# A change to a kernel

A Trainium2 kernel in Tile. Each change is traced through the code before it is run; then its result is given, and at the end why.

## The inputs

From the reference program:

~~~python
D_MODEL = 1024
BATCH = 1
SEQ = 512
DEPTH = 1
GRID_W = 64
CTX_LEN = 256
EPS = 1e-6
N_MOD = 6
GDN_HEADS = 8
GDN_DK = 128
GDN_DV = 128
GDN_CONV = 5
GDN_CHUNK = 64
DT_MIN = 0.001
DT_MAX = 0.1
GDN_QKV_W = GDN_HEADS * (2 * GDN_DK + GDN_DV)
MLA_HEADS = 8
MLA_Q_LORA = 384
MLA_KV_LORA = 256
MLA_NOPE = 128
MLA_ROPE = 64
MLA_V = 128
MLA_QK = MLA_NOPE + MLA_ROPE
Q_BLOCK = 128
ROPE_THETA = 10000.0
ROPE_AXIS = MLA_ROPE // 2
ROPE_FREQS = ROPE_AXIS // 2
D_FF = 4 * D_MODEL
N_BRANCH = 2
IN_SPLITS = (GDN_QKV_W, GDN_HEADS * GDN_DV, 2 * GDN_HEADS, 2 * GDN_HEADS,
             MLA_Q_LORA, MLA_KV_LORA, MLA_ROPE, N_BRANCH * D_MODEL)
IN_COLS = sum(IN_SPLITS)
kernel_name = 'hybrid_gdn_mla_dit_layer'
_drawn_inputs = setup_inputs
def setup_inputs(seed: int = 0) -> dict:
    key = jax.random.key(seed)
    ks = jax.random.split(key, 24)
    D = D_MODEL
    def nrm(k, shape, scale):
        return jax.random.normal(k, shape, jnp.float32) * scale
    def gain(k, n):
        return 1.0 + nrm(k, (DEPTH, n), 0.02)
    dt = jnp.exp(jax.random.uniform(ks[9], (DEPTH, 2, GDN_HEADS), jnp.float32,
                                    minval=math.log(DT_MIN), maxval=math.log(DT_MAX)))
    return {
        'x': nrm(ks[0], (BATCH, SEQ, D), 1.0),
        'c': nrm(ks[1], (BATCH, D), 1.0),
        'ctx': nrm(ks[2], (BATCH, CTX_LEN, D), 1.0),
        'c_ctx': nrm(ks[3], (D,), 1.0),
        'w_mod': nrm(ks[4], (DEPTH, D, N_MOD * D), D ** -0.5),
        'b_mod': nrm(ks[5], (DEPTH, N_MOD * D), 0.01),
        'norm_attn': gain(ks[6], D),
        'norm_mlp': gain(ks[7], D),
        'w_in': nrm(ks[8], (DEPTH, D, IN_COLS), D ** -0.5),
        'conv_qkv': nrm(ks[10], (DEPTH, GDN_CONV, GDN_QKV_W), GDN_CONV ** -0.5),
        'gdn_a_log': jnp.log(jax.random.uniform(ks[11], (DEPTH, 2, GDN_HEADS), jnp.float32, minval=1.0, maxval=16.0)),
        'gdn_dt_bias': dt + jnp.log(-jnp.expm1(-dt)),
        'gdn_out_norm': gain(ks[12], GDN_DV),
        'mla_q_a_norm': gain(ks[13], MLA_Q_LORA),
        'mla_kv_a_norm': gain(ks[14], MLA_KV_LORA),
        'w_uq': nrm(ks[15], (DEPTH, MLA_Q_LORA, MLA_HEADS * MLA_QK), MLA_Q_LORA ** -0.5),
        'w_ukv': nrm(ks[16], (DEPTH, MLA_KV_LORA, MLA_HEADS * (MLA_NOPE + MLA_V)), MLA_KV_LORA ** -0.5),
        'q_norm': gain(ks[17], MLA_QK),
        'k_norm': gain(ks[18], MLA_QK),
        'w_branch_gdn': nrm(ks[19], (DEPTH, GDN_HEADS * GDN_DV, D), (GDN_HEADS * GDN_DV) ** -0.5),
        'w_branch_mla': nrm(ks[20], (DEPTH, MLA_HEADS * MLA_V, D), (MLA_HEADS * MLA_V) ** -0.5),
        'w_out': nrm(ks[21], (DEPTH, D, D), D ** -0.5),
        'w_mlp_in': nrm(ks[22], (DEPTH, D, D_FF), D ** -0.5),
        'w_mlp_out': nrm(ks[23], (DEPTH, D_FF, D), 0.5 * D_FF ** -0.5),
    }
def setup_inputs(seed=0):
    import zlib
    import numpy as np
    out = dict(_drawn_inputs(seed))
    spreads = {}
    factors = {'b_mod': 4.212,
     'norm_attn': 7.325,
     'norm_mlp': 21.55,
     'gdn_out_norm': 24.088,
     'mla_q_a_norm': 8.0,
     'mla_kv_a_norm': 23.646,
     'q_norm': 8.0,
     'k_norm': 8.0}
    for name, (base, spread) in spreads.items():
        noise = np.random.default_rng([zlib.crc32(name.encode()), seed]).standard_normal(out[name].shape)
        drawn = base * np.exp(spread * noise) if base else spread * noise
        out[name] = jnp.asarray(drawn.astype(out[name].dtype))
    for name, factor in factors.items():
        out[name] = (out[name] * factor).astype(out[name].dtype)
    return out
~~~

## The kernel

This version passes the check below. Parts that the changes do not touch are left out, as marked.

~~~python
from contextlib import ExitStack
import concourse.bass as bass
import concourse.tile as tile
from concourse import mybir
from concourse._compat import with_exitstack
F32 = mybir.dt.float32
F32R = mybir.dt.float32r
AF = mybir.ActivationFunctionType
ALU = mybir.AluOpType
AX = mybir.AxisListType
PSUM = bass.MemoryType.PSUM
DRAM = bass.MemoryType.DRAM
P = 128
LOW = 1000000
AHEAD = 100
KT = 8
NL = 512
NC = 256
NT = NL + NC
H = 8
EPS = 1e-6
NE = 32
KEEP = 4
# ... lines 24 to 28 left out
def _masks():
# ... lines 30 to 38 left out
    parts = {
# ... lines 40 to 57 left out
    res = []
# ... lines 59 to 73 left out
def tile_layer(ctx, tc, I, out, stop=None, dbg=None):
# ... lines 75 to 79 left out
    def bc(ap, shape):
        return ap.to_broadcast(shape)
    cst = ctx.enter_context(tc.tile_pool(name="cst", bufs=1, reuse_waits="tile"))
    wp = ctx.enter_context(tc.tile_pool(name="wp", bufs=2, reuse_waits="tile", side="right"))
    ps = ctx.enter_context(tc.tile_pool(name="ps", bufs=1, reuse_waits="tile", space=PSUM))
    dr = ctx.enter_context(tc.tile_pool(name="dr", bufs=1, space=DRAM))
    banks = {"d": 2, "t": 1, "p": 2, "c": 2, "e": 1}
    def bank(tag):
        return ps.tile([P, 512], F32, tag=tag, name=tag, bufs=banks[tag])
    def v4(t):
        return t.rearrange("p (a b) -> p a b", b=128)
    hpool = tc.tile_pool(name="hp", bufs=1, reuse_waits="tile", side="right")
    hp = hpool.__enter__()
    hTh = hp.tile([P, KT, NL], F32R, name="hTh")
    hTl = hp.tile([P, KT, NL], F32R, name="hTl")
    cTh = hp.tile([P, KT, NC], F32R, name="cTh")
    cTl = hp.tile([P, KT, NC], F32R, name="cTl")
    stpool = tc.tile_pool(name="st", bufs=1, reuse_waits="tile")
    st = stpool.__enter__()
    xt = st.tile([P, KT, NL], F32, name="xt")
    ct = st.tile([P, KT, NC], F32, name="ct")
    epool = tc.tile_pool(name="ep", bufs=1, reuse_waits="tile", side="right")
    ep = epool.__enter__()
    mk = cst.tile([P, I["masks"].shape[1]], F32, name="mk")
    mk2 = ep.tile([P, I["early"].shape[1]], F32, name="mk2")
# ... lines 105 to 107 left out
    ident = M("ident")
    ncol = P + sum(w for _, w in SMALL)
    nc.sync.dma_start(mk[:, 0:ncol], I["masks"][:, 0:ncol])
    for k in range(0, KT, 2):
        nc.sync.dma_start(xt[:, k:k + 2, :], I["xT"][:, k:k + 2, :])
    ccol = M("cc").rearrange("p (k r) -> p k r", r=2)
    bmod, nattn, nmlp, alog, dtb, onorm, qan, kvan = (
# ... lines 115 to 119 left out
    expt = cst.tile([P, 2, 16], F32, name="expt")
    pool.memset(expt[:, 0, :], -0.5)
    pool.memset(expt[:, 1, :], 0.5)
    onesf = cst.tile([P, P], F32, name="onesf")
    pool.memset(onesf, 1.0)
    def power(out_ap, in_ap, n, half):
        e = expt[:, 1 if half else 0, 0:n]
        pool.tensor_tensor(out_ap, in_ap, e, ALU.pow)
    convh = cst.tile([P, 24, 5], F32, name="convh")
    act.mul(convh, conv, 0.5)
    onh = cst.tile([P, 1], F32, name="onh")
    act.mul(onh, onorm, 0.5)
    def ahead():
        return tc.high_priority(offset=AHEAD)
# ... lines 134 to 140 stand in the diff
            wf = wp.tile([P, WN], F32, tag="wf", name="wf", bufs=4)[:, :step * n]
            if keep is None:
# ... lines 143 to 150 stand in the diff
            res += [(wh[:, n * i:n * i + n], wl[:, n * i:n * i + n]) for i in range(step)]
        return res
    def mm3(po, lh, ll, rh, rl, first, last):
        pe.matmul(po, lh, rh, start=first, stop=False)
        pe.matmul(po, lh, rl, start=False, stop=False)
        pe.matmul(po, ll, rh, start=False, stop=last)
    def split_sb(full, hi, lo):
        act.copy(hi, full)
        dve.tensor_tensor(lo, full, f32(hi), ALU.subtract)
    sil = cst.tile([P, KT, 32], F32, name="sil")
    pool.memset(sil, 0.0)
    th = cst.tile([P, KT, 2], F32, name="th")
    act.activation(th, ccol, AF.Tanh, scale=0.5)
    chalf = cst.tile([P, KT, 2], F32, name="chalf")
    dve.tensor_scalar(chalf, ccol, 0.5, None, op0=ALU.mult)
    dve.scalar_tensor_tensor(sil[:, :, 0:2], th, 1.0, chalf, ALU.add, ALU.mult)
    mcol = cst.tile([P, 6, KT, 2], F32, name="mcol")
    def strips(po, ws, kt):
        for j, w in enumerate(ws):
            pe.matmul(po[32 * j:32 * j + 32, :], sil[:, kt, :], w, start=(kt == 0), stop=(kt == KT - 1),
                      skip_group_check=True)
    def gemv_step(q, acc, kt, ws):
        n = 1024 // len(ws)
        sc = sil[:, kt, 0:1]
        for i, w in enumerate(ws):
            c = slice(n * i, n * i + n)
            nc.sync.dma_start(w, I["w_mod"][q - 2, kt][:, c])
            if kt == 0:
                dve.tensor_scalar(acc[:, c], w, sc, None, op0=ALU.mult)
            else:
                dve.scalar_tensor_tensor(acc[:, c], w, sc, acc[:, c], ALU.mult, ALU.add)
    def gemv_end(q, acc, tag):
        pt = bank(tag)[:, 0:8]
        for j in range(8):
            pe.matmul(pt[:, j:j + 1], acc[:, 128 * j:128 * j + 128], onesf[:, 0:1], start=True, stop=True)
        dve.tensor_tensor(mcol[:, q, :, 0], pt, bmod[:, 8 * q:8 * q + 8], ALU.add)
    amod = cst.tile([P, KT, 2], F32, name="amod")
    amlp = cst.tile([P, KT, 1], F32, name="amlp")
# ... lines 189 to 233 stand in the diff
        nb = n // P
        pss = bank(tag)
        sacc = st.tile([P, n], F32, tag=f"acc{r}", name="acc")
        act.activation(sacc, t[:, 0, :], AF.Square)
        for kt in range(1, KT):
            sq = st.tile([P, NL], F32, tag="sq", name="sq", bufs=2)[:, :n]
            act.activation(sq, t[:, kt, :], AF.Square)
            dve.tensor_tensor(sacc, sacc, sq, ALU.add)
        for b in range(nb):
            pe.matmul(pss[:, b:b + 1], sacc[:, 128 * b:128 * b + 128], onesf[:, 0:1], start=True, stop=True)
        var = st.tile([P, 4], F32, tag="var", name="var", bufs=2)[:, :nb]
        rs = st.tile([P, 4], F32, tag="rs", name="rs", bufs=2)[:, :nb]
        dve.tensor_scalar(var, pss[:, 0:nb], 1.0 / 1024, EPS, op0=ALU.mult, op1=ALU.add)
        power(rs, var, nb, False)
        dg = st.tile([P, 4, P], F32, tag="dg", name="dg", bufs=2)[:, :nb, :]
        dve.tensor_tensor(dg, bc(ident.unsqueeze(1), [P, nb, P]), bc(rs.unsqueeze(2), [P, nb, P]), ALU.mult)
        po = bank(tag)[:, :n]
        for b in range(nb):
            pe.matmul(po[:, 128 * b:128 * b + 128], onesf, dg[:, b, :], start=True, stop=True)
        rb = st.tile([P, n], F32, tag=f"acc{r}", name="rb")
        act.copy(rb, po)
# ... lines 255 to 261 stand in the diff
            wm = wmp.tile([P, 2, 512], F32, tag="wm", name="wm")
            nc.sync.dma_start(wm, I["w_mod0"][qf, k2 // 2])
            for i in range(2):
                strips(po, [wm[:, i, 128 * j:128 * j + 128] for j in range(4)], k2 + i)
        rows = st.tile([P, P], F32, tag="rows", name="rows")
        act.copy(rows, po)
        pt = bank("c")[:, 0:128]
        pe.transpose(pt, rows, ident)
        dve.tensor_tensor(mcol[:, 0:2, qf::4, :], pt.rearrange("p (q j r) -> p q j r", q=2, j=2)[:, :, :, 0:2],
                          bc(bmod[:, 0:16].rearrange("p (q k) -> p q k", q=2)[:, :, qf::4].unsqueeze(3), [P, 2, 2, 2]),
                          ALU.add)
        dve.scalar_tensor_tensor(amod[:, qf::4, :], mcol[:, 1, qf::4, :], 1.0,
                                 bc(nattn[:, qf::4].unsqueeze(2), [P, 2, 2]), ALU.add, ALU.mult)
    def modulate(kt, t, n, rb, hh, hl, r):
        u = st.tile([P, n], F32, tag=f"full{r}", name="full", bufs=2)
        sh = mcol[:, 0, kt, r:r + 1]
        dve.scalar_tensor_tensor(u, t[:, kt, :], amod[:, kt, r:r + 1], rb, ALU.mult, ALU.mult)
        act.activation(hh[:, kt, :], u, AF.Identity, bias=sh)
        dve.scalar_tensor_tensor(hl[:, kt, :], u, sh, f32(hh[:, kt, :]), ALU.add, ALU.subtract)
    for qf in range(4):
# ... lines 282 to 312 stand in the diff
    ekd = cst.tile([P, 6, 2, 8], F32, name="ekd")
    egl = cst.tile([P, 6, 2, 8], F32, name="egl")
    ghi = cst.tile([P, 6, 16], F32R, name="ghi")
    glo = cst.tile([P, 6, 16], F32R, name="glo")
    with tc.tile_pool(name="gt", bufs=1, reuse_waits="tile", side="right") as gt:
        bf = beta.rearrange("p a d h -> p a (d h)")
        act.activation(bf, lg[:, :, 0:16], AF.Exp, scale=-1.0)
        dve.tensor_scalar(bf, bf, 1.0, None, op0=ALU.add)
        dve.reciprocal(bf, bf)
# ... lines 322 to 324 left out
        dve.tensor_tensor(dx, lg[:, :, 16:32], bc(dtb.unsqueeze(1), [P, 6, 16]), ALU.add)
# ... lines 326 to 328 left out
        act.activation(e, ab, AF.Exp, scale=-1.0)
# ... lines 330 to 341 left out
        g = gt.tile([P, 6, 16], F32, name="g")
        dve.scalar_tensor_tensor(g, dx, 0.0, ln, ALU.max, ALU.add)
        dve.scalar_tensor_tensor(g, g, -1.0, bc(ea.unsqueeze(1), [P, 6, 16]), ALU.mult, ALU.mult)
        split_sb(g, ghi, glo)
        gf = g.rearrange("p a b -> p (a b)")
        for n, dst in ((("le", "ge"), egc), (("gt", "lt"), ekd), (("ones", "ones"), egl)):
            for d in range(2):
                po = bank("c")[:, :96]
# ... lines 350 to 359 stand in the diff
    rope(nc, natw, krd[:, 2:6, 0, :], kw[:, 2:6, :], ropec, ropes)
# ... lines 361 to 373 stand in the diff
    gp = gpool.__enter__()
    gxpool = tc.tile_pool(name="gx", bufs=1, reuse_waits="tile")
    gx = gxpool.__enter__()
    gypool = tc.tile_pool(name="gy", bufs=1, reuse_waits="tile")
    gy = gypool.__enter__()
    def project(chunk, with_ctx):
        pl = bank("d")
        pc = bank("d")[:, :NC] if with_ctx else None
        for k0 in (0, 4):
            for kt in range(k0, k0 + 4):
                mm3(pl, *chunk[kt], hTh[:, kt, :], hTl[:, kt, :], kt == 0, kt == KT - 1)
            if with_ctx:
                for kt in range(k0, k0 + 4):
                    mm3(pc, *chunk[kt], cTh[:, kt, :], cTl[:, kt, :], kt == 0, kt == KT - 1)
        return pl, pc
    def convolve(pl, pc, ch, dst, nctx):
        raw = gx.tile([P, NT], F32, tag="raw", name="raw")
        for src, o, L in ((pl, nctx, NL), (pc, 0, NC)):
            if src is None:
                continue
            act.copy(raw[:, o:o + L], src)
            src = raw[:, o:o + L]
            act.activation(dst[:, o:o + L], src, AF.Identity, scale=convh[:, ch, 2:3])
            for i in (0, 1, 3, 4):
                s = i - 2
                a, z = max(0, -s), L - max(0, s)
                dve.scalar_tensor_tensor(dst[:, o + a:o + z], src[:, a + s:z + s], convh[:, ch, i:i + 1],
                                         dst[:, o + a:o + z], ALU.mult, ALU.add)
        n = nctx + NL
        tt = raw[:, :n]
        act.activation(tt, dst, AF.Tanh)
        dve.scalar_tensor_tensor(dst, tt, 1.0, dst, ALU.add, ALU.mult)
    def transposes(src, nb, tag):
        res = []
        b = 0
        while b < nb:
            n = min(4, nb - b)
            t = bank(tag)
            for q in range(n):
                pe.transpose(t[:, 128 * q:128 * q + 128], src[:, 128 * (b + q):128 * (b + q) + 128], ident)
# ... lines 414 to 420 stand in the diff
        vn = gp.tile([P, 2, 6, P], F32, tag="vn", name="vn", bufs=2)
        ssq = gp.tile([P, 2, 6], F32, tag="ssq", name="ssq", bufs=2)
        ssk = gp.tile([P, 2, 6], F32, tag="ssk", name="ssk", bufs=2)
        nk = gp.tile([P, 2, 6], F32, tag="nk", name="nk", bufs=2)
        r2 = gp.tile([P, 2, 6], F32, tag="r2", name="r2", bufs=2)
# ... lines 426 to 432 stand in the diff
                for q in range(n):
                    act.activation(junk, kn[:, h, b + q, :], AF.Square, accum_out=ssk[:, h, b + q:b + q + 1])
            dve.tensor_scalar(ssk[:, h, :], ssk[:, h, :], EPS, None, op0=ALU.add)
            power(nk[:, h, :], ssk[:, h, :], 6, True)
            dve.reciprocal(r2[:, h, :], ssk[:, h, :])
        res = (kT, qT, kn, vn, ssq, ssk, nk, r2)
        gram = gdn_gram(pr, res)
        for h in range(2):
            hd = 2 * pr + h
            vT = gx.tile([P, NT], F32, tag="vT", name="vT")
            pl, pc = project(wchunk(I["w_qkv"][16 + hd], eng=pool), True)
            convolve(pl, pc, 16 + hd, vT, NC)
            for t, b, n in transposes(vT, 6, "t"):
                for q in range(n):
                    act.activation(vn[:, h, b + q, :], t[:, 128 * q:128 * q + 128], AF.Copy,
                                   scale=nk[:, h, b + q:b + q + 1])
        for h in range(2):
            hd = 2 * pr + h
            pl, _ = project(wchunk(I["w_qkv"][hd], eng=pool), False)
            convolve(pl, None, hd, qT[:, h, :], 0)
            for t, b, n in transposes(qT[:, h, :], 4, "t"):
                for q in range(n):
                    act.activation(junk, t[:, 128 * q:128 * q + 128], AF.Square,
                                   accum_out=ssq[:, h, b + q:b + q + 1])
        return res, gram
    def flat(t):
        return t.rearrange("p a b -> p (a b)")
    def gdn_gram(pr, ops):
        kT, qT, kn, vn, ssq, ssk, nk, r2 = ops
        h0 = 2 * pr
        br2 = gp.tile([P, 6, 2, 2], F32, tag="br2", name="br2", bufs=2)
        bkd = gp.tile([P, 6, 2, 2], F32, tag="bkd", name="bkd", bufs=2)
        sA = gx.tile([P, 6, 2, 2], F32, tag="sA", name="sA")
        dve.tensor_tensor(br2, beta[:, :, :, h0:h0 + 2],
                          bc(r2.rearrange("p h b -> p b h").unsqueeze(2), [P, 6, 2, 2]), ALU.mult)
# ... lines 468 to 470 left out
        A = gp.tile([P, 12, P], F32, tag="A", name="A", bufs=2)
        QK = gp.tile([P, 8, P], F32, tag="QK", name="QK", bufs=2)
# ... lines 473 to 515 left out
    def gdn_prep(pr, ops, gram):
        kT, qT, kn, vn, ssq, ssk, nk, r2 = ops
        A, QK, br2, bkd, dA = gram
# ... lines 519 to 613 left out
    def gdn_chain(pr, ops, prep):
        kT, qT, kn, vn, ssq, ssk, nk, r2 = ops
# ... lines 616 to 619 left out
        order = ([0, 1, 2, 3, 4, 5], [1, 0, 5, 4, 3, 2])
# ... lines 621 to 631 left out
        D = range(2)
        HH = range(2)
        for step in range(6):
            bs = [order[d][step] for d in D]
# ... lines 636 to 710 left out
    def gdn_out(pr, res):
        ob, ssq = res
        h0 = 2 * pr
        so = gp.tile([P, 2, 4], F32, tag="so", name="so")
        junk = gp.tile([P, 2, P], F32, tag="y", name="y", bufs=2)[:, 0, :]
        rq = gp.tile([P, 2, 4], F32, tag="rq", name="rq")
        f = gp.tile([P, 2, 4], F32, tag="f", name="f")
        for h in range(2):
            for b in range(4):
                act.activation(junk, ob[:, h, b, :], AF.Square, accum_out=so[:, h, b:b + 1])
        dve.tensor_scalar(rq, ssq[:, :, 0:4], EPS, 128.0, op0=ALU.add, op1=ALU.mult)
        dve.reciprocal(rq, rq)
        dve.tensor_tensor(f, so, rq, ALU.mult)
        dve.tensor_scalar(f, f, 1.0 / 128, EPS, op0=ALU.mult, op1=ALU.add)
        dve.reciprocal(f, f)
        dve.tensor_tensor(f, f, rq, ALU.mult)
        power(so.rearrange("p a b -> p (a b)"), f.rearrange("p a b -> p (a b)"), 8, True)
        for h in range(2):
            hd = h0 + h
# ... lines 730 to 732 left out
            tz = gp.tile([P, NL], F32, tag="sz", name="sz")
            act.dma_start(tz, d_z[hd])
            dve.scalar_tensor_tensor(tz, t, onh, tz, ALU.mult, ALU.mult)
            act.dma_start(d_y[:, hd, :], tz)
    def gate_chunk(i):
        pz, _ = project(wchunk(I["w_gate"][i], eng=pool), False)
        tz = gy.tile([P, NL], F32, tag="tanh", name="tg")
        act.activation(tz, pz, AF.Tanh, scale=0.5)
        nc.sync.dma_start(d_gate[i], tz)
    def z_chunk(hd):
        pz, _ = project(wchunk(I["w_z"][hd], eng=pool), False)
        tz = gy.tile([P, NL], F32, tag="tanh", name="tz")
# ... lines 745 to 759 stand in the diff
        fill(0)
    gdn_out(0, gdn_chain(0, ops0, prep0))
    prep1 = gdn_prep(1, ops1, gram1)
    ops2, gram2 = gdn_in(2)
    with low():
        fill(1)
    gdn_out(1, gdn_chain(1, ops1, prep1))
    prep2 = gdn_prep(2, ops2, gram2)
    ops3, gram3 = gdn_in(3)
# ... lines 769 to 772 left out
    gypool.__exit__(None, None, None)
    gxpool.__exit__(None, None, None)
    hpool.__exit__(None, None, None)
    res3 = gdn_chain(3, ops3, prep3)
    lpool = tc.tile_pool(name="lp", bufs=1, reuse_waits="tile", side="right")
    lp = lpool.__enter__()
    rows = lp.tile([P, 896], F32, name="rows")
    nc.sync.dma_start(rows, I["rows"])
# ... lines 781 to 785 left out
    act.copy(onesr, onesf)
    cqh = lp.tile([P, 3, NL], F32R, name="cqh")
    cql = lp.tile([P, 3, NL], F32R, name="cql")
    ckh = lp.tile([P, 2, NT], F32R, name="ckh")
    ckl = lp.tile([P, 2, NT], F32R, name="ckl")
    mrpool = tc.tile_pool(name="mr", bufs=1, reuse_waits="tile", side="right")
    mr = mrpool.__enter__()
    krx = lp.tile([P, NT], F32R, name="krx")
    for src, th_, tl_, nk, w in ((d_cq, cqh, cql, 3, 128), (d_kv, ckh, ckl, 2, 256)):
        for c0 in range(0, src.shape[2], w):
            c = slice(c0, c0 + w)
# ... lines 797 to 802 stand in the diff
    act.copy(krx, raw)
    dve.tensor_tensor(krx[64:128], raw[64:128], f32(krx[64:128]), ALU.subtract)
    ym = [gp.tile([P, 2, NL], F32, tag=t, name="ym", bufs=2) for t in ("qT", "qT", "QK", "QK")]
    mpool = tc.tile_pool(name="mp", bufs=1, reuse_waits="tile")
    mp = mpool.__enter__()
    def split_ps(src, hi, lo):
        act.copy(hi, src)
        dve.tensor_tensor(lo, src, f32(hi), ALU.subtract)
    turn = [0]
    def pbank(pr):
        turn[0] += 1
        return bank("tece"[turn[0] % 4] if pr else "tdd"[turn[0] % 3])
    def queries(pr):
        uk = wchunk(I["w_uq"][pr], 3, 384)
        qn = mr.tile([P, 1536], F32, tag="qn", name="qn").rearrange("p (a h n) -> p a h n", a=4, h=2)
        ssq = mr.tile([P, 4, 2], F32, tag="ssq", name="ssq")
        junk = mr.tile([P, 256], F32, tag="rsw", name="junk")
        for b in range(4):
            po = pbank(pr)[:, :384]
            c = slice(128 * b, 128 * b + 128)
            for k in range(3):
                mm3(po, cqh[:, k, c], cql[:, k, c], *uk[k], k == 0, k == 2)
            for h in range(2):
                act.activation(junk[:, :192], po[:, 192 * h:192 * h + 192], AF.Square, accum_out=ssq[:, b, h:h + 1])
# ... lines 827 to 833 stand in the diff
            rope(nc, mr, qr[:, h, :, 0, :], qn[:, :, h, 128:192], ropec, ropes)
            act.copy(qr[:, h, :, 1, :], qr[:, h, :, 0, :])
        return qn, qr, sc
    def operands(pr, h, qs, late=False):
        qn, qr, sc = qs
        uk = wchunk(I["w_ukv"][2 * pr + h], 2, 256)
        kn = mr.tile([P, 6, P], F32, tag="kn", name="kn", bufs=2)
        v2 = gp.tile([P, 2, 6, P], F32R, tag="A", name="v2", bufs=2)
        ssk = mr.tile([P, 6], F32, tag="ssk", name="ssk", bufs=2)
        rk = mr.tile([P, 6], F32, tag="rk", name="rk", bufs=2)
        junk = mr.tile([P, 128], F32, tag="junk", name="junk2")
        for b2 in range(3):
            po = pbank(pr or late).rearrange("p (a n) -> p a n", a=2)
            for bb in range(2):
                c = slice(256 * b2 + 128 * bb, 256 * b2 + 128 * bb + 128)
                for k in range(2):
                    mm3(po[:, bb], ckh[:, k, c], ckl[:, k, c], *uk[k], k == 0, k == 1)
            bs = slice(2 * b2, 2 * b2 + 2)
            for bb in range(2):
                act.activation(junk, po[:, bb, 0:128], AF.Square, accum_out=ssk[:, 2 * b2 + bb:2 * b2 + bb + 1])
            split_ps(po[:, :, 128:256], v2[:, 0, bs, :], v2[:, 1, bs, :])
            dve.tensor_tensor(kn[:, bs, :], po[:, :, 0:128], bc(krow[:, 0:128].unsqueeze(1), [P, 2, P]), ALU.mult)
        dve.tensor_tensor(ssk, ssk, sskr, ALU.add)
        dve.tensor_scalar(ssk, ssk, 1.0 / 192, EPS, op0=ALU.mult, op1=ALU.add)
        power(rk, ssk, 6, False)
        dgs = []
        rks = [mr.tile([P, 6], F32R, tag=t, name="rkr", bufs=2) for t in ("rkh", "rkl")]
        split_sb(rk, *rks)
        for rr, tag in zip(rks, ("dg", "dgl")):
            dg = mr.tile([P, 6, P], F32R, tag=tag, name="dg")
            pool.tensor_tensor(dg, bc(ident.unsqueeze(1), [P, 6, P]), bc(f32(rr).unsqueeze(2), [P, 6, P]), ALU.mult)
            dgs.append(dg.rearrange("p a b -> p (a b)"))
# ... lines 866 to 877 left out
        kh = mp.tile([P, NT], F32R, tag="kh", name="kh", bufs=2)
        kl = mp.tile([P, NT], F32R, tag="kl", name="kl", bufs=2)
        for b0, n in ((0, 4), (4, 2)):
            c = slice(128 * b0, 128 * (b0 + n))
            t = pbank(pr or late)[:, :128 * n]
            for b in range(n):
                pe.transpose(t[:, 128 * b:128 * b + 128], kn[:, b0 + b, :], ident)
            split_ps(t, kh[:, c], kl[:, c])
        rkb = mp.tile([P, NT], F32, tag="rkb", name="rkb", bufs=2)
        for b0, n in ((0, 4), (4, 2)):
            t = pbank(pr or late)[:, :128 * n]
            for i, dg in enumerate(dgs):
                pe.matmul(t, onesr, dg[:, 128 * b0:128 * (b0 + n)], start=(i == 0), stop=(i == 1))
            act.copy(rkb[:, 128 * b0:128 * (b0 + n)], t)
        return qh, ql, qrh, qrl, kh, kl, rkb, v2[:, 0], v2[:, 1], sc
    def attention(pr, h, ops):
        qh, ql, qrh, qrl, kh, kl, rkb, vh, vl, sc = ops
        for q2 in range(2):
            pth = gp.tile([P, 6, 256], F32R, tag="kT", name="pth", bufs=2)
            ptl = gp.tile([P, 6, 256], F32R, tag="kn", name="ptl", bufs=2)
            for qq in range(2):
                qb = 2 * q2 + qq
                c = slice(128 * qb, 128 * qb + 128)
                mx = mp.tile([P, 4], F32, tag="mx", name="mx", bufs=3)
                pr_ = gp.tile([P, 2, NT], F32, tag="vn", name="pp", bufs=2)
                sx = pr_[:, 1, :]
                pr_ = pr_[:, 0, :]
                for kk in range(2):
                    s = bank("d")[:, :384]
                    ks = slice(384 * kk, 384 * kk + 384)
                    mm3(s, qh[:, c], ql[:, c], kh[:, ks], kl[:, ks], True, False)
                    pe.matmul(s, qrh[:, c], krx[:, ks], start=False, stop=False)
                    pe.matmul(s, qrl[:, c], krx[:, ks], start=False, stop=True)
                    dve.tensor_tensor_reduce(sx[:, ks], s, rkb[:, ks], 1.0, mx[:, 0:1] if kk else -3.0e38,
                                             ALU.mult, ALU.max, accum_out=mx[:, kk:kk + 1])
                dve.scalar_tensor_tensor(mx[:, 3:4], mx[:, 1:2], -1.0, sc[:, qb, h:h + 1], ALU.mult, ALU.mult)
# ... lines 914 to 920 stand in the diff
                        pe.transpose(t[:, 128 * b:128 * b + 128], pr_[:, 128 * (b0 + b):128 * (b0 + b) + 128], ident)
                    tv = t.rearrange("p (a b) -> p a b", b=128)
                    split_ps(tv, pth[:, b0:b0 + 3, 128 * qq:128 * qq + 128], ptl[:, b0:b0 + 3, 128 * qq:128 * qq + 128])
            po = bank("p")[:, :256]
            for b in range(6):
                mm3(po, vh[:, b, :], vl[:, b, :], pth[:, b, :], ptl[:, b, :], b == 0, b == 5)
            act.copy(ym[pr][:, h, 256 * q2:256 * q2 + 256], po)
    qs = queries(0)
# ... lines 929 to 957 left out
    ygpool = tc.tile_pool(name="yg", bufs=1, reuse_waits="tile", side="right")
    yg = ygpool.__enter__()
    ytpool = tc.tile_pool(name="yt", bufs=1, reuse_waits="tile", side="right")
# ... lines 961 to 964 left out
    mgpool = tc.tile_pool(name="mg1", bufs=1, reuse_waits="tile", side="right")
# ... lines 966 to 975 left out
        po = bank("d")
        for kt in range(KT):
# ... lines 978 to 982 left out
    x1pool = tc.tile_pool(name="x1p", bufs=1, reuse_waits="tile")
# ... lines 984 to 987 left out
    yspool = tc.tile_pool(name="ysp", bufs=1, reuse_waits="tile")
# ... lines 989 to 991 left out
    mgp = tc.tile_pool(name="mg", bufs=1, reuse_waits="tile")
# ... lines 993 to 1001 left out
        po = bank("d")
        for kt in range(KT):
# ... lines 1004 to 1019 left out
    acc = mg.tile([P, NL], F32, name="acc")
# ... lines 1021 to 1025 left out
        po = bank("d")[:, 0:c.stop - c.start]
        for kt in range(KT):
            mm3(po, *w[kt], rh[:, kt, c], rl[:, kt, c], kt == 0, kt == KT - 1)
        return po
    def residual(ot, w, c):
        po = product(w, ysh, ysl, c)
# ... lines 1032 to 1034 left out
        else:
            sq = mg.tile([P, NL], F32, tag="gt", name="sq", bufs=2)[:, c]
            act.activation(sq, x1[:, ot, c], AF.Square)
            dve.tensor_tensor(acc[:, c], acc[:, c], sq, ALU.add)
    def statistics(i, c):
        pss = bank("c")
# ... lines 1041 to 1043 left out
        var = mg.tile([P, 2], F32, tag="var", name="var", bufs=2)
        rs = mg.tile([P, 2], F32, tag="rs", name="rs", bufs=2)
        dve.tensor_scalar(var, pss[:, 0:2], 1.0 / 1024, EPS, op0=ALU.mult, op1=ALU.add)
        power(rs, var, 2, False)
        dg = mg.tile([P, 2, P], F32, tag="dg", name="dg", bufs=2)
# ... lines 1049 to 1054 left out
        for kt in range(KT):
# ... lines 1056 to 1076 left out
    ws = [wchunk(I["w_out"][ot], keep=wk) for ot in range(KT - KEEP, KT)]
# ... lines 1078 to 1088 left out
    with tc.tile_pool(name="ml", bufs=1, reuse_waits="tile") as ml:
# ... lines 1090 to 1094 left out
        for qt in range(4):
            ah, al = [], []
            if qt == 0:
                ws = [wchunk(I["w_mi"][f], keep=wk) for f in range(KEEP)]
                for f in range(KEEP):
                    ah.append(ml.tile([P, NL], F32R, tag="ah", name="ah", bufs=16))
                    al.append(ml.tile([P, NL], F32R, tag="al", name="al", bufs=16))
                for c, tags in zip(halves, ("ddpp", "cctd")):
                    pos = [bank(t)[:, 0:NC] for t in tags]
# ... lines 1104 to 1110 left out
            for f in range(len(ah), 8):
# ... lines 1112 to 1115 left out
                ah.append(ml.tile([P, NL], F32R, tag="ah", name="ah", bufs=16))
                al.append(ml.tile([P, NL], F32R, tag="al", name="al", bufs=16))
# ... lines 1118 to 1123 left out
            for ot in range(KT):
# ... lines 1125 to 1131 left out
                if qt == 3 and out is not None:
                    act.dma_start(out[:, ot, :], x1[:, ot, :])
    ygpool.__exit__(None, None, None)
    x1pool.__exit__(None, None, None)
def rope(nc, tp, dst, src, c, s):
    dve = nc.vector
    sw = tp.tile([P, 4, 64], F32, tag="rsw", name="rsw")
    s4 = src.rearrange("p b (a h f) -> p b a h f", a=2, h=2)
# ... lines 1140 to 1143 left out
    dve.tensor_tensor(dst, src, c, ALU.mult)
    dve.tensor_tensor(dst, dst, sw, ALU.add)
def layout(inputs):
    import numpy as np
    c_ = np.ascontiguousarray
    g = {k: np.asarray(v) for k, v in inputs.items()}
    def col(a):
        return c_(a.reshape(-1, P).T)
    def chunks(w):
        k, n = w.shape
        return c_(w.reshape(k // P, P, n // P, P).transpose(2, 1, 0, 3))
    def kpn(w):
        k, n = w.shape
        return w.reshape(k // P, P, n).transpose(1, 0, 2)
    def rep(a):
        return c_(np.broadcast_to(a.reshape(1, -1), (P, a.size)))
    w_in = g["w_in"][0]
    A = {}
    A["xT"] = c_(kpn(g["x"][0].T))
    A["cxT"] = c_(kpn(g["ctx"][0].T))
    wm = g["w_mod"][0].reshape(KT, P, 6, 1024)
    A["w_mod0"] = c_(wm[:, :, 0:2].reshape(4, 2, P, 2, 2, 4, P).transpose(5, 0, 2, 1, 3, 4, 6).reshape(4, 4, P, 2, 512))
# ... lines 1166 to 1172 stand in the diff
    A["w_bg"] = chunks(g["w_branch_gdn"][0])
    A["w_bm"] = chunks(g["w_branch_mla"][0])
    A["w_out"] = chunks(g["w_out"][0])
    A["w_mi"] = chunks(g["w_mlp_in"][0])
    A["w_mo"] = c_(chunks(g["w_mlp_out"][0]).reshape(8, P, 4, 8, P).transpose(0, 2, 1, 3, 4))
    t = np.arange(NL)
    inv = np.power(np.float32(10000.0), -np.arange(16, dtype=np.float32) / np.float32(16)).astype(np.float32)
    ac = []
    as_ = []
    for pos in (t // 64, t % 64):
        ang = pos.astype(np.float32)[:, None] * inv
        cs, sn = np.cos(ang), np.sin(ang)
        ac += [cs, cs]
        as_ += [-sn, sn]
    small = {"cc": np.stack([g["c"][0].reshape(KT, P), g["c_ctx"].reshape(KT, P)], -1).transpose(1, 0, 2),
# ... lines 1188 to 1192 left out
    for n, parts in (("rope_c", ac), ("rope_s", as_)):
        a = np.concatenate(parts, 1).astype(np.float32)
        small[n] = a.reshape(4, P, 64).transpose(1, 0, 2)
    A["masks"], A["early"] = _masks()
    for n, a in small.items():
        lo, hi = MASKS[n]
        A["early" if n in EARLY else "masks"][:, lo:hi] = a.reshape(P, hi - lo)
    A["rows"] = c_(np.concatenate([rep(g["q_norm"][0]), small["kn_row"], small["rope_c"].reshape(P, 256),
                                   small["rope_s"].reshape(P, 256)], 1))
    return A
# ... lines 1203 to 1219 left out
~~~

## The check

Each version is built for the chip and then run in the instruction-level simulator with its race detector on. The run must end, and the outputs must be finite and agree with the reference within bounds. A version can fail by a data race, a semaphore race, a deadlock, NaN or inf, wrong values, a read of memory that it has not written, or a refusal by the build. The simulator fills memory that was never written with NaN and refuses most reads of bytes that still belong to an earlier tile. Tile gives a tile its slot at its first write; tiles of one tag take their slots in the order in which the code first writes them, while other ready work may be reordered; a deadlock over slots is found when the kernel is built.

## Change 1, to the kernel above

~~~diff
--- before.py
+++ after.py
@@ -134,7 +134,7 @@
     def low():
         return tc.high_priority(offset=-LOW)
     WN = 512
-    def wchunk(src, nk=KT, n=P, eng=dve, keep=None):
+    def wchunk(src, nk=KT, n=P, eng=dve, keep=None, kbufs=2 * KEEP):
         step = min(nk, WN // n)
         res = []
         for k in range(0, nk, step):
@@ -143,8 +143,8 @@
                 wh = wp.tile([P, WN], F32R, tag="wh", name="wh", bufs=3)[:, :step * n]
                 wl = wp.tile([P, WN], F32R, tag="wl", name="wl", bufs=3)[:, :step * n]
             else:
-                wh = keep.tile([P, WN], F32R, tag="kh", name="kh", bufs=2 * KEEP)
-                wl = keep.tile([P, WN], F32R, tag="kl", name="kl", bufs=2 * KEEP)
+                wh = keep.tile([P, WN], F32R, tag="kh", name="kh", bufs=kbufs)
+                wl = keep.tile([P, WN], F32R, tag="kl", name="kl", bufs=kbufs)
             nc.sync.dma_start(wf.rearrange("p (k n) -> p k n", k=step), src[:, k:k + step])
             act.copy(wh, wf)
             eng.tensor_tensor(wl, wf, f32(wh), ALU.subtract)
@@ -189,45 +189,18 @@
     ghalf = cst.tile([P, KT, 1], F32, name="ghalf")
     d_cq = dr.tile([P, 3, NL], F32, name="d_cq")
     d_kv = dr.tile([P, 2, NT], F32, name="d_kv")
+    d_rs = dr.tile([P, NT], F32, name="d_rs")
     d_kr = dr.tile([P, NT], F32, name="d_kr")
     d_z = dr.tile([8, P, NL], F32, name="d_z")
     d_y = dr.tile([P, 8, NL], F32, name="d_y")
     d_gate = dr.tile([16, P, NL], F32, name="d_gate")
     sskr = cst.tile([P, 6], F32, name="sskr")
+    epsq = cst.tile([P, 4], F32, name="epsq")
     natpool = tc.tile_pool(name="nat", bufs=1, reuse_waits="tile", side="right")
     natw = natpool.__enter__()
     lg = natw.tile([P, 6, 32], F32, name="lg")
     kro = natw.tile([P, 6, 64], F32, name="kro")
-    def hblk(b, kt):
-        if b < 2:
-            return cTh[:, kt, 128 * b:128 * b + 128], cTl[:, kt, 128 * b:128 * b + 128]
-        b -= 2
-        return hTh[:, kt, 128 * b:128 * b + 128], hTl[:, kt, 128 * b:128 * b + 128]
     order = (0, 4, 1, 5, 2, 6, 3, 7)
-    def natural(pos, kts, ws):
-        for kt, (w,) in zip(kts, ws):
-            for b, po in pos:
-                mm3(po, *hblk(b, kt), *w, kt == order[0], kt == order[-1])
-    def spill(piece, b, po, tag):
-        w = 256 if piece == 1 else 384
-        src = po[:, 32:288] if piece == 1 else po
-        ss = natw.tile([P, 2], F32, tag="nss", name="ss", bufs=2)
-        junk = natw.tile([P, 384], F32, tag="njunk", name="junk")
-        raw = natw.tile([P, 384], F32, tag="nraw", name="raw", bufs=4)
-        act.activation(junk[:, :w], src, AF.Square, accum_out=ss[:, 0:1])
-        dve.tensor_scalar(ss[:, 1:2], ss[:, 0:1], 1.0 / w, EPS, op0=ALU.mult, op1=ALU.add)
-        power(ss[:, 0:1], ss[:, 1:2], 1, False)
-        dve.tensor_scalar(raw[:, :w], src, ss[:, 0:1], None, op0=ALU.mult)
-        t = bank(tag)
-        res = natw.tile([P, 3, P], F32, tag="nres", name="nres", bufs=2)
-        wn = kvan if piece == 1 else qan
-        for k in range(w // P):
-            pe.transpose(t[:, 128 * k:128 * k + 128], raw[:, 128 * k:128 * k + 128], ident)
-            act.activation(res[:, k, :], t[:, 128 * k:128 * k + 128], AF.Copy, scale=wn[:, k:k + 1])
-        if piece == 1:
-            nc.sync.dma_start(d_kv[:, :, 128 * b:128 * b + 128], res[:, 0:2, :])
-        else:
-            nc.sync.dma_start(d_cq[:, :, 128 * b - NC:128 * b - NC + 128], res)
     wmpool = tc.tile_pool(name="wm", bufs=8, reuse_waits="tile")
     wmp = wmpool.__enter__()
     def rms(t, n, r, tag):
@@ -255,7 +228,11 @@
         return rb
     rx = rms(xt, NL, 0, "t")
     pm = bank("c")
-    pos1 = [(b, bank(g)[:, :352]) for b, g in zip((2, 3, 4, 5, 0, 1), ("d", "d", "t", "p", "p", "e"))]
+    spool = tc.tile_pool(name="sp", bufs=1, reuse_waits="tile")
+    sp = spool.__enter__()
+    wlk = [sp.tile([P, KT, 96], t, name="wlk") for t in (F32, F32R, F32R)]
+    pre = [(bank(t), bank(t)[:, :NC]) for t in "dp"]
+    plk = (bank("e")[0:96, :], bank("t")[0:96, :NC])
     def modulation(qf):
         po = pm[:, 128 * qf:128 * qf + 128]
         for k2 in range(0, KT, 2):
@@ -282,31 +259,47 @@
         kts = (qf, qf + 4)
         modulation(qf)
         if qf == 0:
+            nc.sync.dma_start(wlk[0], I["w_lk"])
+            split_sb(*wlk)
+            parts = [([(wlk[1][:, kt, :], wlk[2][:, kt, :]) for kt in range(KT)], plk)]
             for k in range(0, KT, 4):
                 nc.sync.dma_start(ct[:, k:k + 4, :], I["cxT"][:, k:k + 4, :])
+            for h in range(2):
+                parts.append((wchunk(I["w_qkv"][8 + h], eng=pool, keep=sp, kbufs=4), pre[h]))
         for kt in kts:
             modulate(kt, xt, NL, rx, hTh, hTl, 0)
-        w = [wchunk(I["w_nat"][:, kt:kt + 1, 384:736], 1, 352) for kt in kts]
-        natural(pos1[:4], kts, w)
+        for w, (pl, pc) in parts:
+            for kt in kts:
+                mm3(pl, *w[kt], hTh[:, kt, :], hTl[:, kt, :], kt == order[0], kt == order[-1])
         if qf == 0:
             rc = rms(ct, NC, 1, "c")
         for kt in kts:
             modulate(kt, ct, NC, rc, cTh, cTl, 1)
-        natural(pos1[4:], kts, w)
+        for w, (pl, pc) in parts:
+            for kt in kts:
+                mm3(pc, *w[kt], cTh[:, kt, :], cTl[:, kt, :], kt == order[0], kt == order[-1])
         if qf == 1:
             nc.sync.dma_start(mk[:, ncol:], I["masks"][:, ncol:])
             nc.sync.dma_start(mk2, I["early"])
     maskr = cst.tile([P, 2, P], F32R, name="maskr")
     act.copy(maskr[:, 0, :], M("gt"))
     act.copy(maskr[:, 1, :], M("lt"))
+    spool.__exit__(None, None, None)
     wmpool.__exit__(None, None, None)
     stpool.__exit__(None, None, None)
-    for (b, po) in pos1:
-        act.copy(lg[:, b, :], po[:, 0:32])
-        act.copy(kro[:, b, :], po[:, 288:352])
-        junk = natw.tile([P, 384], F32, tag="njunk", name="junk")
-        act.activation(junk[:, :64], po[:, 288:352], AF.Square, accum_out=sskr[:, b:b + 1])
-        spill(1, b, po, "c")
+    lkt = natw.tile([96, NT], F32, name="lkt")
+    for po, o in zip(plk, (NC, 0)):
+        n = po.shape[1]
+        act.copy(lkt[:, o:o + n], po)
+        t = bank("c")[:, 0:96 * (n // P)].rearrange("p (b n) -> p b n", n=96)
+        for b in range(n // P):
+            pe.transpose(t[:, b, :], lkt[:, o + 128 * b:o + 128 * b + 128], ident[0:96, 0:96])
+        bs = slice(o // P, (o + n) // P)
+        act.copy(lg[:, bs, :], t[:, :, 0:32])
+        act.copy(kro[:, bs, :], t[:, :, 32:96])
+    junk = natw.tile([P, 64], F32, tag="njunk", name="junk")
+    for b in range(6):
+        act.activation(junk, kro[:, b, :], AF.Square, accum_out=sskr[:, b:b + 1])
     beta = cst.tile([P, 6, 2, 8], F32, name="beta")
     egc = cst.tile([P, 6, 2, 8], F32, name="egc")
     negc = cst.tile([P, 6, 2, 8], F32, name="negc")
@@ -350,10 +343,7 @@
                 pe.matmul(po, M(n[d]), gf, start=True, stop=True)
                 act.activation(dst[:, :, d, :], po.rearrange("p (a d h) -> p a d h", a=6, d=2)[:, :, d, :], AF.Exp)
         dve.tensor_scalar(negc, egc, -1.0, None, op0=ALU.mult)
-    pos0 = [(b, bank(g)[:, :384]) for b, g in zip(range(2, 6), ("d", "d", "p", "p"))]
-    for kt in order:
-        natural(pos0, (kt,), [wchunk(I["w_nat"][:, kt:kt + 1, 0:384], 1, 384)])
-    kw = natw.tile([P, 6, 64], F32, tag="njunk", name="kw")
+    kw = natw.tile([P, 6, 64], F32, name="kw")
     krd = natw.tile([P, 6, 2, 64], F32, tag="krd", name="krd")
     dve.tensor_tensor(kw, kro, bc(krow[:, 128:192].unsqueeze(1), [P, 6, 64]), ALU.mult)
     dve.tensor_copy(krd[:, 0:2, 0, :], kw[:, 0:2, :])
@@ -361,13 +351,11 @@
     dve.tensor_copy(krd[:, :, 1, :], krd[:, :, 0, :])
     krt = natw.tile([P, NT], F32, tag="krt", name="krt")
     for b0, n in ((0, 4), (4, 2)):
-        t = bank("t")[:, :128 * n]
+        t = bank("c")[:, :128 * n]
         for b in range(n):
             pe.transpose(t[:, 128 * b:128 * b + 128], krd[:, b0 + b].rearrange("p a b -> p (a b)"), ident)
         act.copy(krt[:, 128 * b0:128 * (b0 + n)], t)
     nc.sync.dma_start(d_kr, krt)
-    for b, po in pos0:
-        spill(0, b, po, "c")
     natpool.__exit__(None, None, None)
     epool.__exit__(None, None, None)
     gpool = tc.tile_pool(name="gp", bufs=1, reuse_waits="tile")
@@ -414,7 +402,7 @@
             res.append((t, b, n))
             b += n
         return res
-    def gdn_in(pr):
+    def gdn_in(pr, pre=None):
         kT = gp.tile([P, 2, NT], F32, tag="kT", name="kT", bufs=2)
         qT = gp.tile([P, 2, NL], F32, tag="qT", name="qT", bufs=2)
         kn = gp.tile([P, 2, 6, P], F32, tag="kn", name="kn", bufs=2)
@@ -426,7 +414,7 @@
         junk = gx.tile([P, P], F32, tag="junk", name="junk")
         for h in range(2):
             hd = 2 * pr + h
-            pl, pc = project(wchunk(I["w_qkv"][8 + hd], eng=pool), True)
+            pl, pc = pre[h] if pre else project(wchunk(I["w_qkv"][8 + hd], eng=pool), True)
             convolve(pl, pc, 8 + hd, kT[:, h, :], NC)
             for t, b, n in transposes(kT[:, h, :], 6, "t"):
                 act.copy(kn[:, h, b:b + n, :], v4(t)[:, :n, :])
@@ -745,15 +733,61 @@
         act.activation(tz, pz, AF.Tanh, scale=0.5)
         dve.scalar_tensor_tensor(tz, tz, 1.0, pz, ALU.add, ALU.mult)
         nc.sync.dma_start(d_z[hd], tz)
-    todo = [("z", i) for i in range(8)] + [("g", i) for i in range(16)]
-    fills = [todo[:10], todo[10:16], todo[16:]]
+    accs = {}
+    def latent_chunk(kind, i):
+        last, wn, dst = (2, qan, d_cq) if kind == "q" else (1, kvan, d_kv)
+        pl, pc = project(wchunk(I["w_cq" if kind == "q" else "w_ckv"][i], eng=pool), kind == "k")
+        if i == 0:
+            accs[kind] = gx.tile([P, NT], F32, tag="vT", name="acc")
+        acc = accs[kind]
+        for src, o in ((pl, 0 if kind == "q" else NC), (pc, 0)):
+            if src is None:
+                continue
+            c = slice(o, o + src.shape[1])
+            tz = gy.tile([P, NL], F32, tag="tanh", name="tl")[:, :src.shape[1]]
+            act.activation(tz, src, AF.Copy, scale=wn[:, i:i + 1])
+            nc.sync.dma_start(dst[:, i, c], tz)
+            if i == 0:
+                act.activation(acc[:, c], src, AF.Square)
+            else:
+                sq = gy.tile([P, NL], F32, tag="tanh", name="sq")[:, :src.shape[1]]
+                act.activation(sq, src, AF.Square)
+                pool.tensor_tensor(acc[:, c], acc[:, c], sq, ALU.add)
+        if i < last:
+            return
+        nb = 4 if kind == "q" else 6
+        pss = bank("d")
+        for b in range(nb):
+            pe.matmul(pss[:, b:b + 1], acc[:, 128 * b:128 * b + 128], onesf[:, 0:1], start=True, stop=True)
+        if kind == "q":
+            dve.tensor_scalar(epsq, pss[:, 0:4], 192 * EPS / 384, 192 * EPS * EPS, op0=ALU.mult, op1=ALU.add)
+            return
+        var = gx.tile([P, 6], F32, tag="var", name="var")
+        rs = gx.tile([P, 6], F32, tag="rs", name="rs")
+        dve.tensor_scalar(var, pss[:, 0:6], 1.0 / 256, EPS, op0=ALU.mult, op1=ALU.add)
+        power(rs, var, 6, False)
+        for b0, n in ((0, 4), (4, 2)):
+            dg = gy.tile([P, NL], F32, tag="tanh", name="dg")[:, :128 * n]
+            pool.tensor_tensor(v4(dg), bc(ident.unsqueeze(1), [P, n, P]), bc(rs[:, b0:b0 + n].unsqueeze(2), [P, n, P]),
+                               ALU.mult)
+            po = bank("d")[:, :128 * n]
+            pe.matmul(po, onesf, dg, start=True, stop=True)
+            tz = gy.tile([P, NL], F32, tag="tanh", name="tr")[:, :128 * n]
+            act.copy(tz, po)
+            nc.sync.dma_start(d_rs[:, 128 * b0:128 * (b0 + n)], tz)
+    todo = [("q", i) for i in range(3)] + [("k", i) for i in range(2)]
+    todo += [("z", i) for i in range(8)] + [("g", i) for i in range(16)]
+    FILLS = (11, 6, 12)
+    fills = [todo[sum(FILLS[:i]):sum(FILLS[:i + 1])] for i in range(3)]
     def fill(pr):
         for kind, i in fills[pr]:
             if kind == "z":
                 z_chunk(i)
+            elif kind == "g":
+                gate_chunk(i)
             else:
-                gate_chunk(i)
-    ops0, gram0 = gdn_in(0)
+                latent_chunk(kind, i)
+    ops0, gram0 = gdn_in(0, pre)
     prep0 = gdn_prep(0, ops0, gram0)
     ops1, gram1 = gdn_in(1)
     with low():
@@ -797,6 +831,10 @@
             raw = wp.tile([P, WN], F32, tag="wf", name="raw", bufs=4)[:, :nk * w]
             raw = raw.rearrange("p (a b) -> p a b", a=nk)
             nc.sync.dma_start(raw, src[:, :, c])
+            if nk == 2:
+                rsb = wp.tile([P, WN], F32, tag="wf", name="rsb", bufs=4)[:, :w]
+                nc.sync.dma_start(rsb, d_rs[:, c])
+                dve.tensor_tensor(raw, raw, bc(rsb.unsqueeze(1), [P, 2, w]), ALU.mult)
             split_sb(raw, th_[:, :, c], tl_[:, :, c])
     raw = mr.tile([P, NT], F32, tag="dg", name="raw")
     nc.sync.dma_start(raw, d_kr)
@@ -827,7 +865,7 @@
             dve.tensor_tensor(qn[:, b], po.rearrange("p (h n) -> p h n", h=2), bc(qrow.unsqueeze(1), [P, 2, 192]),
                               ALU.mult)
         sc = mp.tile([P, 4, 2], F32, tag="sc", name="sc", bufs=2)
-        dve.tensor_scalar(ssq, ssq, 1.0, 192 * EPS, op0=ALU.mult, op1=ALU.add)
+        dve.tensor_tensor(ssq, ssq, bc(epsq.unsqueeze(2), [P, 4, 2]), ALU.add)
         power(sc.rearrange("p a b -> p (a b)"), ssq.rearrange("p a b -> p (a b)"), 8, False)
         qr = mr.tile([P, 1024], F32, tag="qr", name="qr").rearrange("p (h a b c) -> p h a b c", h=2, a=4, b=2)
         for h in range(2):
@@ -914,7 +952,7 @@
                 sm = mp.tile([P, 4], F32, tag="sm", name="sm", bufs=3)
                 act.activation(pr_, sx, AF.Exp, scale=sc[:, qb, h:h + 1], bias=mx[:, 3:4], accum_out=sm[:, 2:3])
                 dve.reciprocal(sm[:, 3:4], sm[:, 2:3])
-                dve.tensor_scalar(pr_, pr_, sm[:, 3:4], None, op0=ALU.mult)
+                pool.tensor_tensor(pr_, pr_, bc(sm[:, 3:4], [P, NT]), ALU.mult)
                 for b0 in (0, 3):
                     t = bank("p")[:, :384]
                     for b in range(3):
@@ -1166,7 +1204,9 @@
     A["w_mod"] = c_(wm[:, :, 2:].transpose(2, 0, 1, 3))
     A["w_qkv"] = chunks(w_in[:, :3072])
     A["w_z"] = chunks(w_in[:, 3072:4096])
-    A["w_nat"] = c_(kpn(np.concatenate([w_in[:, 4128:4512], w_in[:, 4096:4128], w_in[:, 4512:4832]], 1)))
+    A["w_lk"] = c_(kpn(np.concatenate([w_in[:, 4096:4128], w_in[:, 4768:4832]], 1)))
+    A["w_cq"] = chunks(w_in[:, 4128:4512])
+    A["w_ckv"] = chunks(w_in[:, 4512:4768])
     A["w_gate"] = chunks(w_in[:, 4832:])
     A["w_uq"] = c_(g["w_uq"][0].reshape(3, P, 4, 384).transpose(2, 1, 0, 3))
     A["w_ukv"] = c_(g["w_ukv"][0].reshape(2, P, 8, 256).transpose(2, 1, 0, 3))
~~~

### Trace

1. The diff, hunk by hunk.
- `wchunk` gains `kbufs`, the slot count of tags "kh", "kl" in the `keep` pool.
- New DRAM tile `d_rs` [P,768], new `epsq` [P,4]; `hblk`, `natural`, `spill` removed.
- New left pool `sp`; `wlk` is three [P,8,96] tiles; `pre` takes PSUM d,d,p,p; `plk` takes e[0:96] and t[0:96,:256].
- `qf` loop: `w_lk` load and split, two kept weight chunks, transposed `mm3` groups.
- `lkt` [96,768], transposes into "c", copies to `lg`, `kro`, squares to `sskr`.
- `pos0` removed, `kw` gets its own tag, the `krt` transposes move from "t" to "c".
- `gdn_in(pr, pre)` uses `pre[h]` for pair 0.
- `latent_chunk` (tags "vT", "tanh", "var", "rs", bank "d"), fills 11/6/12.
- `ckh`/`ckl` load multiplied by `d_rs` through tag "wf".
- `ssq` adds `epsq`.
- Softmax normalisation moves to GpSimd.
- Layout: `w_lk`, `w_cq`, `w_ckv` replace `w_nat`.

2. `wlk` slots. The line is `wlk = [sp.tile([P, KT, 96], t, name="wlk") for t in (F32, F32R, F32R)]`, and the pool is `tc.tile_pool(name="sp", bufs=1, ...)`. No `tag=` and no `bufs=` is passed. The default tag follows the tile's name, and tiles of one tag share `bufs` slots. The kernel's own usage agrees: untagged tiles in one-buffer pools all carry distinct names (`hTh`, `hTl`, `cTh`, `cTl`), and comprehensions pass distinct tags, as in `for t in ("rkh", "rkl")`. All three `wlk` tiles therefore fall under one tag with one slot of 8·96·4 = 3072 bytes per partition.

3. Running `qf == 0` by hand with that slot.
- `nc.sync.dma_start(wlk[0], I["w_lk"])` is the first write of `wlk[0]`; it takes the slot.
- `split_sb(*wlk)` issues `act.copy(hi, full)`, which reads `wlk[0]` and first-writes `wlk[1]`. `wlk[1]` needs the slot.
- The slot is released only after all accessors of `wlk[0]` finish. Besides the load, those are this same `act.copy` and `dve.tensor_tensor(lo, full, f32(hi), ALU.subtract)`, which itself needs `wlk[1]`.
- Does any line give a second slot? `kbufs=4` applies only to "kh" and "kl" inside `wchunk`. The subtract needs three live tiles of the tag at once, and `wlk[1]`, `wlk[2]` stay live until the matmuls of `qf == 3`.

The copy waits on a release that waits on the copy. This cycle holds on every schedule, and it is a deadlock over slots.

4. Kept chunks. `wchunk(..., keep=sp, kbufs=4)` has `step = min(8, 512 // 128) = 4`, so two trips per call and two calls: four "kh" and four "kl" tiles, against 4 slots each. All fit together. `w[kt]` for kt 0..7 indexes the 8 pairs in `res`. "wf" (4 slots) is freed after each `act.copy` and GpSimd subtract, both SBUF-only.

5. PSUM slots in the `qf` loop. `pre` uses d twice and p twice, matching `banks`. `plk[1]` is tag "t" with one slot; `rms(xt, NL, 0, "t")` writes `pss` then `po`, each released by its reader (`var`, then `act.copy(rb, po)`) before `plk[1]` is first written by the context `mm3`. Tag "c": `pm` holds one slot, and `pt`, `pss`, `po` rotate through the other, each read at once. Six accumulators sit in six banks, none shared.

6. Accumulation flags. qf=0 runs kt 0,4; qf=1 runs 1,5; qf=3 runs 3,7. `order[0]` is 0 and `order[-1]` is 7, so `start` falls on the first matmul and `stop` on the last. The Trainium skill, PSUM — Partial Sum Buffer, states that a first matmul clears the bits over its bank on the quadrants written; `plk` writes 96 partitions, three whole quadrants, in banks with no second group. Shapes: stationary [128,96], moving [128,512], output [96,512].

7. `lkt`. First trip: o=256, n=512, four transposes into 96·4 = 384 columns of "c", `bs` = 2..5. Second trip: o=0, n=256, two transposes, `bs` = 0..1. All six blocks of `lg` and `kro` are written before the `sskr` squares read `kro`. `w_lk` columns 0:32 are `w_in[4096:4128]` (the 2×16 gate logits) and 32:96 are 4768:4832; 4128+384+256 = 4768 confirms the rope block. Both reads of `t` are on ScalarE.

8. `pre` lifetime. The d and p banks stay held until `convolve` in `gdn_in(0, pre)`. The printed code in between uses only "c", which the change of `bank("t")` to `bank("c")` keeps. `gdn_gram` runs after both `convolve` calls have copied `pre` to `raw`; its body is left out. The removed `pos0` and `spill` blocks take with them only their own tile dependencies.

9. `latent_chunk` slots. `fills[0]` is q0..q2, k0, k1, z0..z5; 11+6+12 = 29 = 5+8+16. `acc` takes "vT" (one slot in `gx`) after both `vT` tiles of `gdn_in(1)` in code order. The q `acc` is released by four `pss` matmuls over columns 0:512, exactly those written. The k `acc` is written at 256:768 from `pl` and 0:256 from `pc`, and six matmuls read it. For k1, `pss = bank("d")` needs a slot while `pl`, `pc` hold both; their readers are the Copy and Square activations, which need only "tanh", freed by a DMA or the GpSimd add. That chain ends without a cycle. `dg` then `po` then `tz` likewise: `tz` waits for the matmul that reads `dg`, and the second `po` takes the slot left by `pss`.

10. Values on the query side. With r² = ms + EPS and unnormalised q' = r·q, the factor 1/sqrt(Σq² + 192·EPS) applied to q equals 1/sqrt(Σq'² + 192·EPS·r²) applied to q'. `epsq` = 192·EPS·Σ/384 + 192·EPS², which is 192·EPS·r². Partition is the token within block b in both `epsq` and `ssq`. `epsq` is written in fill 0, before `queries`.

11. Values on the key side. `d_rs` holds rs broadcast over partitions for columns 0:512 and 512:768, context first, the same order as `d_kv`. The load loop takes c0 = 0, 256, 512 with `raw` [P,2,256] and `rsb` [P,256], two of four "wf" slots. Both VectorE inputs start at partition 0. The `d_rs` store and load are tracked accesses of one DRAM pool tile.

12. `pool.tensor_tensor(pr_, pr_, bc(sm[:, 3:4], [P, NT]), ALU.mult)` has SBUF operands only. The Trainium skill, GPSIMD Engine Reference, bars PSUM alone for this engine's operands here, and each core touches its own 16 partitions. Legal. The SBUF total with `sp` cannot be formed, since part of it is left out.

13. Weighing. Steps 4 to 12 close as far as the printed lines show. Step 3 does not: three tiles named "wlk" share one slot while `split_sb` needs all three live, on every schedule and in the first trip of the `qf` loop. A space refusal from `sp` is possible but unshown. The forecast is a slot deadlock reported when the kernel is built.

Verdict before the run: it deadlocks (chance of passing: 7 in 100).

### Result

The version deadlocked.

~~~text
DeadlockException: Deadlock detected!
Tile wlk_171 (needed by I-226, InstTensorCopy from kernel.py::158) is waiting for a slot of tag 'wlk' (without tag= or offset=, a tile's tag is its name) of pool 'sp' (bufs=1); all of that tag's slots are held by wlk_170.
Tile wh_1074 (needed by I-1077, InstTensorCopy from kernel.py::149) is waiting for a slot of tag 'wh' (without tag= or offset=, a tile's tag is its name) of pool 'wp' (bufs=3); all of that tag's slots are held by wh_1068, wh_976, wh_982.
Tile d_987 (needed by I-989, InstMatmult from kernel.py::154) is waiting for a slot of tag 'd' (without tag= or offset=, a tile's tag is its name) of pool 'ps' (bufs=2); all of that tag's slots are held by d_173, d_174.
Tile wf_1219 (needed by I-1222, InstDMACopy from kernel.py::148) is waiting for a slot of tag 'wf' (without tag= or offset=, a tile's tag is its name) of pool 'wp' (bufs=4); all of that tag's slots are held by wf_1073, wf_1158, wf_1164, wf_1213.
If the tiles on a line above must be live at the same time, raise bufs= for their tag or give some of them another tag.
  line 1255, in kernel: with _tile.TileContext(nc, schedule_with_timeline_sim=True) as tc:
~~~

## Trying a fix

Steps 2 and 3 of the trace found this fault: `wlk_171` is `wlk[1]`, `wlk_170` is `wlk[0]`, and I-226 is the copy in `split_sb`. The waits on `wh`, `d` and `wf` likely follow from it. The tag needs three slots.

~~~diff
--- before.py
+++ after.py
@@ -231,5 +231,5 @@
     spool = tc.tile_pool(name="sp", bufs=1, reuse_waits="tile")
     sp = spool.__enter__()
-    wlk = [sp.tile([P, KT, 96], t, name="wlk") for t in (F32, F32R, F32R)]
+    wlk = [sp.tile([P, KT, 96], t, name="wlk", bufs=3) for t in (F32, F32R, F32R)]
     pre = [(bank(t), bank(t)[:, :NC]) for t in "dp"]
     plk = (bank("e")[0:96, :], bank("t")[0:96, :NC])
~~~

With `bufs=3` the three tiles hold separate slots, so the copy and the subtract run and `pre` can drain its banks. The patch adds 6144 bytes per partition, which brings `sp` to 9216 bytes for `wlk` plus 16384 for the kept chunks. The risks are the space total, part of which is left out, and a fault in the later latent chunks that the deadlock hid. Both seem smaller than the chance of a clean run. Chance of passing: 77 in 100.

The patched version passed the check.

The run confirms that three slots for tag "wlk" remove the deadlock, and that no second fault lay behind it in the check; the patched version was not run on a chip. The patch cures the fault: source, hi and lo each have their own memory. It adds no order and gives up 6144 bytes per partition of `sp`, no part of the change. The cause guessed, marked as likely, at the other three waits; their end in this run agrees.

## Why change 1 failed

The deciding rule is printed in the message: without `tag=` or `offset=`, a tile's tag is its name, and tiles of one tag share its `bufs` slots. An instruction that reads one tile and first-writes another of the same tag needs two slots at once.

Before the change there was no `wlk`. The other `split_sb` calls printed give their tiles distinct names or tags: `ghi`/`glo`, `cqh`/`cql`, `ckh`/`ckl`, "rkh"/"rkl".

On a chip. The build stops while the instructions are being ordered, so no program exists and nothing reaches a chip.

The trace in hindsight. Steps 2 and 3 decided it, and their conclusions hold: one tag, one slot, and a copy that waits for its own source to be released. One remark in step 2 is too wide: comprehensions do not always pass distinct tags. The comprehension for `ym` passes "qT" twice and "QK" twice, with `bufs=2`. The forecast does not rest on that remark. The counts recheck: 3072 bytes, four "kh" and four "kl" tiles, six banks, fills 11+6+12 = 29.

The patched version differs only in `bufs=3` on the `wlk` line. Its pass settles the space doubt of steps 12 and 13, with two more 3072-byte slots than the failing version. It also supports steps 4 to 12 in the simulator, among them step 8, which rested partly on the left-out body of `gdn_gram`.

To carry over. When several tiles of one pool share a tag, whether by `tag=` or, without `tag=` or `offset=`, by their name, count how many must be live at once, such as the source, hi and lo of a split, against the `bufs` of that tag.
